# A change to a kernel

A Trainium2 kernel in Tile. Each change is traced through the code before it is run; then its result is given, and at the end why.

## The inputs

From the reference program:

~~~python
D_MODEL = 1024
BATCH = 1
SEQ = 1024
DEPTH = 1
MEM_LEN = 256
MIX_W = 512
N_BRANCH = 3
S5_GROUP_CH = 16
S5_GROUPS = MIX_W // S5_GROUP_CH
S5_STATE = 64
GLA_HEADS = 4
GLA_DK = 64
GLA_DV = 128
GLA_GATE_RANK = 16
GLA_TAU = 16.0
GLA_CHUNK = 64
ATT_GROUPS = ((128, 1), (512, 4), (2048, 16))
ATT_HEADS_PER_GROUP = 4
N_ATT_HEADS = ATT_HEADS_PER_GROUP * len(ATT_GROUPS)
ATT_HEAD_DIM = MIX_W // ATT_HEADS_PER_GROUP
ATT_BLOCK = 128
ALIBI_MAX_EXP = 8.0
X_HEADS = 4
X_HEAD_DIM = D_MODEL // X_HEADS
D_FF = 4 * D_MODEL
RMS_EPS = 1e-6
PROJ_WIDTHS = (MIX_W,
               GLA_HEADS * GLA_DK,
               GLA_HEADS * GLA_DK,
               GLA_HEADS * GLA_DV,
               GLA_GATE_RANK,
               GLA_HEADS * GLA_DV,
               N_ATT_HEADS * ATT_HEAD_DIM,
               N_ATT_HEADS * ATT_HEAD_DIM,
               N_ATT_HEADS * ATT_HEAD_DIM,
               N_BRANCH * D_MODEL)
D_IN = sum(PROJ_WIDTHS)
~~~

The reference program's inputs, by name, type and shape:

~~~text
x: float32 [1, 1024, 1024]
mem: float32 [1, 256, 1024]
g_mix: float32 [1, 1024]
w_in: float32 [1, 1024, 9744]
s5_a_re: float32 [1, 32, 64]
s5_a_im: float32 [1, 32, 64]
s5_log_step: float32 [1, 32]
s5_b_re: float32 [1, 32, 64, 16]
s5_b_im: float32 [1, 32, 64, 16]
s5_c_re: float32 [1, 32, 16, 64]
s5_c_im: float32 [1, 32, 16, 64]
s5_d: float32 [1, 512]
w_glu: float32 [1, 512, 512]
b_glu: float32 [1, 512]
w_gla_gate: float32 [1, 16, 256]
b_gla_gate: float32 [1, 256]
g_gla_out: float32 [1, 128]
w_branch: float32 [1, 3, 512, 1024]
w_out: float32 [1, 1024, 1024]
g_mem: float32 [1024]
g_cross: float32 [1, 1024]
w_xq: float32 [1, 1024, 1024]
w_xkv: float32 [1, 1024, 2048]
w_xo: float32 [1, 1024, 1024]
g_mlp: float32 [1, 1024]
w_up: float32 [1, 1024, 4096]
w_down: float32 [1, 4096, 1024]
g_final: float32 [1024]
~~~

## The kernel

This version passes the check below. Parts that the changes do not touch are left out, as marked.

~~~python
import math
from contextlib import ExitStack
import numpy as np
import concourse.bass as bass
import concourse.tile as tile
from concourse import mybir
F32 = mybir.dt.float32
F32R = mybir.dt.float32r
U8 = mybir.dt.uint8
AF = mybir.ActivationFunctionType
ALU = mybir.AluOpType
AX = mybir.AxisListType
PSUM = bass.MemoryType.PSUM
DRAM = bass.MemoryType.DRAM
P = 128
D = 1024
SEQ = 1024
NT = SEQ // P
KD = D // P
FF = 4096
MEM = 256
EPS = 1e-6
C_U, C_GQ, C_GK, C_GV, C_LR, C_AQ, C_AK, C_AV, C_GT = 0, 512, 768, 1024, 1536, 2064, 3600, 5136, 6672
LEVELS = (64, 32, 16, 8, 4, 2, 1)
DIL = (1, 4, 8)
L5 = 8
NCH = SEQ // L5
MW = 5
QS_POOL = 0
PR_ACT = 0
NI = 6
N_WARM = 14
GV_AT = 1
DEF2 = 4
OUT = (NT, P, KD, P)
NWAIT = 2
NSUB = 2
S5_SAVED = {"GTr": [4, 128], "GTi": [4, 128], "CLr": [576], "CLi": [576], "Tz": [8, 128], "ctab": [516], "stab": [516]}
MAGIC = 12582912.0
PI2 = (6.28125, 0.0019350051879882812, 2 * math.pi - 6.28125 - 0.0019350051879882812)
PI_IN = float(np.nextafter(np.float32(math.pi), np.float32(0)))
RATE = {"s5prep": 0.5, "s5a": 0.9, "gprep": 0.7, "gla": 1.0, "s5b": 1.0, "att": 0.8, "merge": 0.7, "tail": 1.8, "loadx": 0.1, "cross": 2.0, "cross2": 2.0, "norm1": 0.8, "norm2": 1.8, "yb": 0.8}
GLA_PRE = (0, 2, 4, 6, 8)
GLA_L0 = 4
GLA_SP = 2
GLA_LV = (0, 2, 4, 6)
GLA_OUT = (0, 2, 4, 5, 7, 9)
GLA_O1 = 4
GLA_PER = 16
GATES_EARLY = [(1, j) for j in range(4)] + [(0, j) for j in range(4)] + [(2, 0)]
MARKS = []
class Sides:
    def __init__(self):
        self.live = []
    def add(self, gen, rate):
        s = [gen, rate, 0.0]
        self.live.append(s)
        return s
    def tick(self, w=1.0):
        for s in list(self.live):
            s[2] += s[1] * w
            while s[2] >= 1.0 and s in self.live:
                s[2] -= 1.0
                self._step(s)
    def _step(self, s):
        try:
            next(s[0])
        except StopIteration:
            self.live.remove(s)
    def finish(self, s):
        while s in self.live:
            self._step(s)
def body(tc, I, out, dbg=None, stop=None):
    nc = tc.nc
    PE, V, S, G, SP = nc.tensor, nc.vector, nc.scalar, nc.gpsimd, nc.sync
    es = ExitStack()
    uid = [0]
    def T(pool, shape, tag, dt=F32, bufs=None):
        uid[0] += 1
        return pool.tile(shape, dt, tag=tag, name=f"{tag}_{uid[0]}", bufs=bufs)
    def tap(name, ap):
        if dbg is not None and name in dbg:
            SP.dma_start(dbg[name], ap)
    def pool(name, **kw):
        return tc.tile_pool(name=name, bufs=1, **kw)
    def open_pool(name, **kw):
        cm = pool(name, **kw)
        p = cm.__enter__()
        return p, lambda: cm.__exit__(None, None, None)
# ... lines 90 to 93 left out
    pm = es.enter_context(tc.tile_pool(name="pm", bufs=3, space=PSUM))
    pq = es.enter_context(tc.tile_pool(name="pq", bufs=5, space=PSUM))
    dr = es.enter_context(tc.tile_pool(name="dr", bufs=1, space=DRAM))
    es.enter_context(tc.manual_schedule())
    def mtile(shape):
        return T(pm, shape, "m")
    def qtile(shape):
        return T(pq, shape, "q")
    def tt(eng, o, a, b, op):
        return eng.tensor_tensor(out=o, in0=a, in1=b, op=op)
    def mul(o, a, b, eng=None):
        return tt(eng or V, o, a, b, ALU.mult)
    def add(o, a, b, eng=None):
        return tt(eng or V, o, a, b, ALU.add)
    def sub(o, a, b, eng=None):
        return tt(eng or V, o, a, b, ALU.subtract)
    def ts(o, a, s1, op0, s2=None, op1=None, eng=None):
        kw = {} if op1 is None else dict(op1=op1)
        return (eng or V).tensor_scalar(out=o, in0=a, scalar1=s1, scalar2=s2, op0=op0, **kw)
    def stt(o, a, s, b, op0, op1):
        return V.scalar_tensor_tensor(out=o, in0=a, scalar=s, in1=b, op0=op0, op1=op1)
    def act(o, a, f, **kw):
        return S.activation(o, a, f, **kw)
    def f(ap):
        return ap.bitcast(F32)
    def split(hi, lo, src):
        S.copy(hi, src)
        sub(lo, src, f(hi))
    last = [""]
    def mark(nm):
        if dbg is not None:
            MARKS.append((nm, last[0]))
    def mm(o, l, r, start=True, stop=True):
        i = PE.matmul(o, l, r, start=start, stop=stop)
        last[0] = i.ins.name if hasattr(i, 'ins') else getattr(i, 'name', '')
    npool, close_n = open_pool("n0", side="right")
    xs = []
    def p0_x(t, q):
        x = T(npool, [P, KD, P], "x", bufs=4)
        q.dma_start(x, I["x"][t])
        xs.append(x)
    p0_x(0, SP)
    gv = T(cst, [P, 5, KD], "gv")
    G.dma_start(gv, I["c_g"])
    ident = T(cst, [P, P], "ident")
    S.dma_start(ident, I["c_ident"])
    lmask = T(cst, [P, 7 * 64], "lmask", U8)
    mhalf = T(cst, [P, 8], "mhalf")
    V.memset(mhalf, -0.5)
# ... lines 143 to 149 left out
    def tr(o, a):
        n = a.shape[0]
        PE.transpose(o, a, ident[:n, :n])
    A_hi = T(slot, [P, KD * SEQ], "A_hi", F32R)
    A_lo = T(slot, [P, KD * SEQ], "A_lo", F32R)
    H = [a.rearrange("p (k n) -> p k n", k=KD) for a in (A_hi, A_lo)]
    H2 = [a.rearrange("p (h k n) -> p h k n", h=2, k=KD) for a in (A_hi, A_lo)]
    sides = Sides()
    state = {}
    blocks = []
    def plan(src):
        blocks.append(src if isinstance(src, list) else [src])
    def kp(ap):
        return ap.rearrange("(k p) c -> p k c", p=P)
    w_in = I["w_in"]
    def win(c0, n=256):
        plan(kp(w_in[:, c0:c0 + n]))
    for j in range(2):
        win(C_LR + 264 * j, 264)
    for c in (C_U, C_U + 256, C_GQ, C_GK):
        win(c)
    for i, (n, j) in enumerate(GATES_EARLY):
        if i == GV_AT:
            win(C_GV)
# ... lines 174 to 193 left out
    NB = FF // 256
# ... lines 195 to 199 left out
    HB = 1056
    class Stream:
        def __init__(self):
            self.i = 0
            self.n_load = 0
            self.raw = []
            self.hl = {}
            self.todo = []
            for x in range(3):
                if x == 2:
                    p0_x(1, SP)
                self.load()
            p0_x(2, SP)
            self.begin(0)
        def load(self):
            i, half = divmod(self.n_load, 2)
            self.n_load += 1
            if i >= len(blocks):
                return
            src = blocks[i]
            k, c = src[0].shape[1], sum(x.shape[2] for x in src)
            r = T(wp, [P, HB], "raw", bufs=3)
            v = r[:, :k // 2 * c].rearrange("p (k c) -> p k c", k=k // 2)
            a = 0
            for x in src:
                SP.dma_start(v[:, :, a:a + x.shape[2]], x[:, half * (k // 2):(half + 1) * (k // 2), :])
                a += x.shape[2]
            self.raw.append(r)
        def begin(self, i):
            if i >= len(blocks):
                return
            src = blocks[i]
            k, c = src[0].shape[1], sum(x.shape[2] for x in src)
            hi = T(wp, [P, 2 * HB], "whi", F32R, bufs=2)
            lo = T(wp, [P, 2 * HB], "wlo", F32R, bufs=2)
            self.hl[i] = (hi, lo, k, c)
            n = k * c
            for q in range(4):
                self.todo.append((hi[:, q * n // 4:(q + 1) * n // 4], lo[:, q * n // 4:(q + 1) * n // 4], q, n // 4))
        def tick(self):
            if self.todo:
                hi, lo, q, n = self.todo.pop(0)
                a = (q % 2) * n
                split(hi, lo, self.raw[0][:, a:a + n])
                if q % 2:
                    self.raw.pop(0)
                    self.load()
        def next(self, ahead=True):
            i = self.i
            self.i += 1
            while self.todo:
                self.tick()
            if ahead:
                self.begin(i + 1)
            hi, lo, k, c = self.hl.pop(i)
            return [x[:, :k * c].rearrange("p (k c) -> p k c", k=k) for x in (hi, lo)]
    ws = Stream()
    clock = [0.0, 0]
    TICK = 1280.0
    late = []
    def defer(fn, n=1):
        late.append((clock[1] + n, fn))
    def flush():
        while late:
            late.pop(0)[1]()
    def spend(ns):
        clock[0] += ns
        while clock[0] >= TICK:
            clock[0] -= TICK
            clock[1] += 1
            while late and late[0][0] <= clock[1]:
                late.pop(0)[1]()
            if clock[1] % 2 == 0:
                ws.tick()
            sides.tick()
    def gemm(ps, lhs, rhs, K):
        for k in range(K):
            lh, ll = lhs(k)
            rh, rl = rhs(k)
            n = 1
            for d in rh.shape[1:]:
                n *= d
            ns = max(107.0, n / 2.4)
            mm(ps, lh, rh, start=(k == 0), stop=False)
            mm(ps, lh, rl, start=False, stop=False)
            mm(ps, ll, rh, start=False, stop=(k == K - 1))
            if k < K - 1:
                spend(3 * ns)
        clock[0] += 3 * ns
    def both(fn):
        return lambda k: (fn(0, k), fn(1, k))
    def rstd(r, ss, n, width):
        ts(r, ss, 1.0 / n, ALU.mult, EPS, ALU.add, eng=G)
        tt(G, r, r, mhalf[:, :width], ALU.pow)
    def root_a(ss):
        n = ss[0].shape[1] // P
        ps = qtile([P, 4])
        for t in range(n):
            for i, a in enumerate(ss):
                mm(ps[:, t:t + 1], a[:, t * P:(t + 1) * P], ones[:, 0:1], start=(i == 0), stop=(i == len(ss) - 1))
        r = T(ev, [P, 4], "rs4", bufs=3)[:, :n]
        ts(r, ps[:, :n], EPS, ALU.add)
        tt(G, r, r, mhalf[:, :n], ALU.pow)
        return r
    def root_b(r, dg):
        n = r.shape[1]
        dg = dg.rearrange("p (t n) -> p t n", n=P)
        mul(dg, ident.unsqueeze(1).to_broadcast([P, n, P]), r.unsqueeze(2).to_broadcast([P, n, P]))
        ps = qtile([P, n * P])
        mm(ps, ones, dg.rearrange("p t n -> p (t n)"))
        return ps
    def tile_sq(p, x):
        sq = T(p, [P, KD, P], "sq", bufs=1 if p is not npool else 2)
        act(sq, x, AF.Square, scale=1.0 / 32)
        red = T(p, [P, P], "red", bufs=2)
        V.tensor_reduce(out=red, in_=sq.rearrange("p k n -> p n k"), op=ALU.add, axis=AX.X)
        return red
    def tile_scale(x, rs, g):
        for k in range(KD):
            stt(x[:, k, :], x[:, k, :], g[:, k:k + 1], rs, ALU.mult, ALU.mult)
    def tile_split(dst, x, t):
        for q in range(2):
            k = slice(4 * q, 4 * q + 4)
            split(dst[0][:, k, t * P:(t + 1) * P], dst[1][:, k, t * P:(t + 1) * P], x[:, k, :])
    gin, close_gin = open_pool("gin")
    gob = T(gin, [P, P], "gob")
    lm32 = T(npool, [P, 7 * 64], "lm32")
    wg = T(gin, [16, 256], "wg")
    bg = T(gin, [P, 2], "bg")
    hs = {}
    def p0_a(t):
        hs[t] = tile_sq(npool, xs[t])
    def p0_m(t):
        hs[t] = root_a([hs[t]])
    def p0_r(t):
        hs[t] = root_b(hs[t], T(npool, [P, P], "rs", bufs=2))
    def p0_s(t):
        tile_scale(xs[t], hs.pop(t), gv[:, 0])
    def p0_b(t):
        tile_split(H, xs[t], t)
    RG_d = T(dr, [P, NT, 512], "RG_d")
    U_d = T(dr, [P, 32, L5, 16], "U_d")
    GT_d = T(dr, [3, KD, P, SEQ], "GT_d")
    YB_d = [T(dr, [P, 4, SEQ], f"YB_d{x}", F32R) for x in range(2)]
    M1_d = T(dr, [KD, P, SEQ], "M1_d")
    s5_d = {n: [T(dr, [P] + w, f"{n}_d{q}") for q in range(4)] for n, w in S5_SAVED.items()}
    LR = T(gin, [P, NT, 16], "LR")
    def r_evac(j, t, ps):
        c0, n = (16, 248) if j == 0 else (0, 264)
        d0 = 0 if j == 0 else 248
        if j == 0:
            S.copy(LR[:, t, :], ps[:, 0:16])
        sg = T(ev, [P, 512], "e1", bufs=2)[:, :n]
        act(sg, ps[:, c0:c0 + n], AF.Sigmoid)
        rg = T(ev, [P, 512], "e2", bufs=2)[:, :n]
        mul(rg, ps[:, c0:c0 + n], sg)
        a = 0
        while a < n:
            b = min(n, a + P - (d0 + a) % P)
            o = (d0 + a) % P
            mul(rg[:, a:b], rg[:, a:b], gob[:, o:o + b - a], eng=G)
            a = b
        SP.dma_start(RG_d[:, t, d0:d0 + n], rg)
    rho = T(cst, [P, 16], "rho")
    def s5a(p, prm):
        N = 16
        def t_(n=N):
            return T(p, [P, n], f"s5t{uid[0]}")
        are, aim, lst, dD, i32, Br, Bi, Cr, Ci = prm
        yield
        D0 = T(p, [32, N, 16], "D0")
        mul(D0, dD.unsqueeze(2).to_broadcast([32, N, 16]), i32.unsqueeze(1).to_broadcast([32, N, 16]))
        step, er, th = t_(), t_(), t_()
        act(step, lst, AF.Exp)
# ... lines 374 to 382 left out
        n_, a_, b_ = t_(), t_(), t_()
        ts(n_, th, 1.0 / (2 * math.pi), ALU.mult, MAGIC, ALU.add)
        ts(n_, n_, MAGIC, ALU.subtract)
        stt(a_, n_, -PI2[0], th, ALU.mult, ALU.add)
        stt(a_, n_, -PI2[1], a_, ALU.mult, ALU.add)
        stt(a_, n_, -PI2[2], a_, ALU.mult, ALU.add)
        ts(a_, a_, PI_IN, ALU.min, -PI_IN, ALU.max)
        sn, cs = t_(), t_()
        act(sn, a_, AF.Sin)
        act(b_, a_, AF.Abs)
        yield
        ts(b_, b_, -1.0, ALU.mult, math.pi / 2, ALU.add)
        act(cs, b_, AF.Sin)
        yield
# ... lines 397 to 409 left out
        mul(x2, m1, aim)
        sub(ci, x1, x2)
        mul(ci, ci, dn)
        yield
        tmp1, tmp2 = T(p, [P, N, 4], "pw1"), T(p, [P, N, 4], "pw2")
        def cmul(dst, a, b, n):
            d, s1, s2 = slice(*dst), slice(*a), b
            w = [P, N, n]
            br = PWr[:, :, s2:s2 + 1].to_broadcast(w)
            bi = PWi[:, :, s2:s2 + 1].to_broadcast(w)
            t1, t2 = tmp1[:, :, :n], tmp2[:, :, :n]
            mul(t1, PWr[:, :, s1], br)
            mul(t2, PWi[:, :, s1], bi)
            sub(PWr[:, :, d], t1, t2)
            mul(t1, PWr[:, :, s1], bi)
            mul(t2, PWi[:, :, s1], br)
            add(PWi[:, :, d], t1, t2)
# ... lines 427 to 446 left out
        r2c, r2s, rc, rs = t_(), t_(), t_(), t_()
# ... lines 448 to 460 left out
        for qd in range(4):
# ... lines 462 to 465 left out
            def lamB(o, a, b, eng):
                mul(o, a[:, js, 7::-1].unsqueeze(3).to_broadcast(w4),
                    b[:, js, :].unsqueeze(2).to_broadcast(w4), eng=eng)
# ... lines 469 to 489 left out
            def lamC(o, a, b, eng):
                mul(o, a[:, js, :].unsqueeze(3).to_broadcast(w9),
                    b[:, js, :].unsqueeze(2).to_broadcast(w9), eng=eng)
            ct = T(p, [P, 4, 9, 16], "ct", bufs=2)
            lamC(CLr, PWr, Cr, V)
            lamC(ct, PWi, Ci, G)
            yield
            sub(CLr, CLr, ct)
            ct = T(p, [P, 4, 9, 16], "ct", bufs=2)
            lamC(CLi, PWr, Ci, V)
            lamC(ct, PWi, Cr, G)
            yield
            fl = lambda a: a.rearrange("p a b c -> p (a b c)")
            stt(fl(CLi), fl(CLi), -1.0, fl(ct), ALU.mult, ALU.subtract)
            G.dma_start(s5_d["CLr"][qd], fl(CLr))
            G.dma_start(s5_d["CLi"][qd], fl(CLi))
# ... lines 506 to 513 left out
            for s in range(L5):
                for x in range(2):
                    SP.dma_start(s5_d["Tz"][qd][s * 16:(s + 1) * 16, x::2, :],
                                 Kpad[x * 16:(x + 1) * 16, :, (7 - s) * 16:(7 - s) * 16 + 128])
            yield
# ... lines 519 to 522 left out
            V.tensor_copy(ctab[:, :, 1], rc[:, js])
            V.tensor_copy(stab[:, :, 1], rs[:, js])
            n = 1
            while n < NCH:
                d, a = slice(n + 1, 2 * n + 1), slice(1, n + 1)
                wb = [P, 4, n]
                bc, bs = (x[:, :, n:n + 1].to_broadcast(wb) for x in (ctab, stab))
                mul(ctab[:, :, d], ctab[:, :, a], bc)
                mul(x1[:, :, :n], stab[:, :, a], bs)
                sub(ctab[:, :, d], ctab[:, :, d], x1[:, :, :n])
                mul(stab[:, :, d], ctab[:, :, a], bs)
                mul(x1[:, :, :n], stab[:, :, a], bc)
# ... lines 535 to 544 left out
    def late_loads():
        G.dma_start(gob, I["g_gla_out"].partition_broadcast(P))
        yield
        G.dma_start(lm32, I["c_lmask"])
        G.dma_start(wg, I["w_gla_gate"])
        G.dma_start(bg, I["b_gla_gate"])
        yield
        G.dma_start(s5prm[0], I["s5_a_re"])
        G.dma_start(s5prm[1], I["s5_a_im"])
        yield
        for x in range(2):
            G.dma_start(s5prm[2][x * 64:(x + 1) * 64, :], I["s5_log_step"][x].partition_broadcast(64))
        yield
        G.dma_start(s5prm[3], I["s5_d"])
        G.dma_start(s5prm[4], I["c_id16"])
        yield
        for i, nm in enumerate(("s5_b_re", "s5_b_im", "s5_c_re", "s5_c_im")):
            G.dma_start(s5prm[5 + i], I[nm])
            yield
    lload = late_loads()
    wps = mtile([P, 512])
    for i in range(N_WARM):
        mm(wps[:, :P], ones, ones)
    p0_a(0)
    p0_m(0)
    p0_r(0)
    p0_s(0)
    ws.tick()
    ws.tick()
    p0_x(3, SP)
    p0_b(0)
    ws.tick()
    ws.tick()
    w01 = [ws.next()]
    p0_a(1)
    p0_m(1)
    p0_r(1)
    p0_s(1)
    ws.tick()
    ws.tick()
    p0_a(2)
    p0_m(2)
    def p1_gemm(t, j):
        w = w01[j]
        ps = mtile([P, 264])
        gemm(ps, both(lambda x, k: H[x][:, k, t * P:(t + 1) * P]), both(lambda x, k: w[x][:, k, :]), KD)
        r_evac(j, t, ps)
    next(lload)
    for t in range(NT):
        p1_gemm(t, 0)
        if t == 0:
            w01.append(ws.next(ahead=False))
        if t + 3 < NT:
            p0_a(t + 3)
        if t + 3 < NT:
            p0_m(t + 3)
        if t + 2 < NT:
            p0_r(t + 2)
        if t + 1 < NT:
            p0_b(t + 1)
        if t + 2 < NT:
            p0_s(t + 2)
        if t + 4 < NT:
            p0_x(t + 4, SP)
        if t < NI:
            p1_gemm(t, 1)
        next(lload, None)
    ws.begin(2)
    for _ in lload:
        pass
    V.tensor_copy(lmask, lm32)
    close_n()
    s5ap, close_s5a = open_pool("s5a", side="right")
    sd_s5a = sides.add(s5a(s5ap, s5prm), RATE["s5prep"])
    for t in range(NI, NT):
        for _ in range(4 // (NT - NI)):
            ws.tick()
        p1_gemm(t, 1)
    tap("hT_hi", f(A_hi))
    def fm(w, evac, rhs, nf=2, nh=2, K=KD, width=512, mid=None):
        for h in range(nh):
            for fi in range(nf):
                if h == 1 and fi == 0 and mid is not None:
                    mid()
                ps = mtile([P, width])
                gemm(ps, both(lambda x, k: w[x][:, k, fi * P:(fi + 1) * P]), both(lambda x, k: rhs(x, k, h)), K)
                evac(fi, h, ps)
    def fmH(w, evac):
        fm(w, evac, lambda x, k, h: H[x][:, k, h * 512:(h + 1) * 512])
    def tm(w, evac, lhs, n=256, K=KD, nt=NT, pre=None):
        for t in range(nt):
            if pre is not None:
                pre(t)
            ps = mtile([P, n])
            gemm(ps, both(lambda x, k: lhs(x, k, t)), both(lambda x, k: w[x][:, k, :]), K)
            evac(t, ps)
    alt = [0]
    def cp(o, a):
        alt[0] ^= 1
        if alt[0]:
            S.copy(o, a)
        else:
            V.tensor_copy(o, a)
    def s5b(p, GH):
        got = [{} for _ in range(5)]
        def load(qd, names):
            if qd > 3:
                return
            for n in names:
                two = n in ("Ut", "ctab", "stab")
                t = got[qd][n] = T(p, [P, 8, P] if n == "Ut" else [P] + S5_SAVED[n], n, bufs=2 if two else 1)
                G.dma_start(t, U_d[:, 8 * qd:8 * qd + 8].rearrange("p g s c -> p g (s c)") if n == "Ut" else s5_d[n][qd])
# ... lines 657 to 661 left out
        for qd in range(4):
# ... lines 663 to 673 left out
            SS = []
            for l in ("GTr", "GTi"):
                o = qtile([P, 4, P])
                for j in range(4):
                    for x in range(2):
                        mm(o[x * 64:(x + 1) * 64, j, :], cur[l][:, j, x * 64:(x + 1) * 64], Ug[:, 2 * j + x, :])
                SS.append(o)
                yield
            Sr, Si = SS
# ... lines 683 to 691 left out
            mul(Vi, Si, c1)
            sub(Vi, Vi, vb)
            yield
            load(qd + 1, ("GTr", "GTi"))
            for v in (Vr, Vi):
                for j in range(4):
                    V.tensor_tensor_scan(out=v[:, j, :], data0=rho[:, j0 + j:j0 + j + 1].to_broadcast([P, NCH]),
                                         data1=v[:, j, :], initial=0.0, op0=ALU.mult, op1=ALU.add)
                yield
            load(qd + 1, ("ctab", "stab"))
# ... lines 702 to 716 left out
            CL = [cur[n].rearrange("p (a b) -> p a b", a=4) for n in ("CLr", "CLi")]
# ... lines 718 to 738 left out
    def gla_prep(p, B):
        LRT = [T(ev, [16, 512], "e1", bufs=2) for q in range(2)]
# ... lines 741 to 780 left out
    def gla(p, B, GQ, GK, GV):
# ... lines 782 to 785 left out
        def tpair(tp, base):
            sl = slice(tp * 256, (tp + 1) * 256)
            b, q_, k_ = B[:, :, sl], GQ[:, :, sl], GK[:, :, sl]
            s = {}
            def at(tick, fn):
                ev_list.append((base + tick, len(ev_list), fn))
            def e0():
                s["Qe"] = T(p, [P, 2, 256], "Qe", bufs=2)
                s["Ke"] = T(p, [P, 2, 256], "Ke")
                s["dp"] = T(ev, [P, 512], "e1", bufs=2).rearrange("p (h n) -> p h n", h=2)
                act(s["Qe"], b, AF.Exp, scale=1.0 / 16)
                bb = b.rearrange("p h (t n) -> p h t n", n=P)
                sub(s["Ke"].rearrange("p h (t n) -> p h t n", n=P), bb[:, :, :, P - 1:P].to_broadcast([P, 2, 2, P]), bb)
                mul(s["dp"], q_, k_, eng=G)
            def e1():
                mul(s["Qe"], s["Qe"], q_)
                act(s["Ke"], s["Ke"], AF.Exp, scale=1.0 / 16)
            def e2():
                Ke = s["Ke"]
                mul(Ke[:, 1, :], Ke[:, 1, :], k_[:, 1, :], eng=G)
                mul(Ke[:, 0, :], Ke[:, 0, :], k_[:, 0, :])
            def e3():
                s["dg"] = dg = qtile([P, 4, 2])
                pst = s["pst"] = qtile([P, 4, P])
                for t in range(2):
                    for hp in range(2):
                        mm(dg[:, t * 2 + hp, :], s["dp"][:, hp, t * P:(t + 1) * P], hsum)
                for t in range(2):
                    for hp in range(2):
                        tr(pst[:, t * 2 + hp, :], s["Ke"][:, hp, t * P:(t + 1) * P])
            def e4():
                s["KeT"] = T(p, [P, 4, P], "KeT", bufs=2)
                S.copy(s["KeT"], s["pst"])
                s["ST"] = T(p, [P, 8, P], "ST", bufs=2)
                mul(s["ST"], s["dg"].rearrange("p a x -> p (a x)").unsqueeze(2).to_broadcast([P, 8, P]),
                    ident.unsqueeze(1).to_broadcast([P, 8, P]))
            for i, fn in enumerate((e0, e1, e2, e3, e4)):
                at(GLA_PRE[i], fn)
            def level(li, Hh, l0):
# ... lines 825 to 827 left out
                def ea():
                    E = r["E"] = T(p, [P, 2, 256], "E", bufs=2)
                    ev_ = r["ev"] = E.rearrange("p h (b x n) -> p h b x n", x=2, n=Hh)
                    ref = bv[:, :, :, 0, Hh - 1:Hh].to_broadcast([P, 2, nb, Hh])
                    sub(ev_[:, :, :, 1, :], bv[:, :, :, 1, :], ref, eng=G)
                    sub(ev_[:, :, :, 0, :], ref, bv[:, :, :, 0, :])
                    act(E, E, AF.Exp, scale=1.0 / 16)
                def eb():
                    E = r["E"]
                    Kt = r["Kt"] = T(p, [P, 2, 256], "Kt", bufs=2)
                    Qt = r["Qt"] = gla_st["Qt"][li % 2]
                    mul(Kt[:, 1, :], E[:, 1, :], k_[:, 1, :], eng=G)
                    mul(Kt[:, 0, :], E[:, 0, :], k_[:, 0, :])
                    for x in range(2):
                        o = slice(x * 64, (x + 1) * 64)
                        qv = q_.rearrange("p h (b x n) -> p h b x n", x=2, n=Hh)[o, :, :, 1, :]
                        mul(Qt[o, :, x, :].rearrange("p h (b n) -> p h b n", n=Hh), r["ev"][o, :, :, 1, :], qv)
                def ec():
                    ps = r["pl"] = qtile([P, 8, 64])
                    for t in range(2):
                        for hp in range(2):
                            a = t * 2 + hp
                            mm(ps[:, 2 * a:2 * a + 2, :], r["Kt"][:, hp, t * P:(t + 1) * P],
                               r["Qt"][:, hp, :, t * 64:(t + 1) * 64])
                def ed():
                    n1 = 64 // Hh
                    V.copy_predicated(
                        s["ST"].rearrange("p h (b x n) -> p h b x n", x=2, n=Hh)[:, :, :, 1, :],
                        lmask[:, li * 64:(li + 1) * 64].rearrange("p (b n) -> p b n", n=Hh).unsqueeze(1).to_broadcast([P, 8, n1, Hh]),
                        r["pl"].rearrange("p h (b n) -> p h b n", n=Hh))
# ... lines 858 to 865 left out
                def oa():
                    po = r["po"] = qtile([P, 4, P])
                    for hp in range(2):
                        mm(po[:, 2 * hp:2 * hp + 2, :], s["Qe"][:, hp, t * P:(t + 1) * P], St[:, hp, :, :], stop=False)
                        for h in (2 * hp, 2 * hp + 1):
                            mm(po[:, h, :], s["ST"][:, t * 4 + h, :], GV[:, tg, h * P:(h + 1) * P], start=False, stop=(h % 2 == 1))
                    pu = r["pu"] = qtile([P, 2, P])
                    for hp in range(2):
                        for x in range(2):
                            h = 2 * hp + x
                            mm(pu[x * 64:(x + 1) * 64, hp, :], s["KeT"][:, t * 2 + hp, x * 64:(x + 1) * 64], GV[:, tg, h * P:(h + 1) * P])
                def ob():
                    rg = r["rg"] = T(p, [P, 512], "rg")
                    SP.dma_start(rg, RG_d[:, tg, :])
                    for hp in range(2):
                        for x in range(2):
                            o = slice(x * 64, (x + 1) * 64)
                            stt(St2[o, hp, x, :], St[o, hp, x, :], eEnd[o, hp, tg:tg + 1], r["pu"][o, hp, :], ALU.mult, ALU.add)
                    st = r["st"] = T(ev, [P, 8], "gst", bufs=2)
                    jk = T(ev, [P, 512], "e1", bufs=2)
                    for h in range(4):
                        act(jk[:, h * P:(h + 1) * P], r["po"][:, h, :], AF.Square, accum_out=st[:, h:h + 1])
                    rstd(st[:, 4:8], st[:, 0:4], P, 4)
                def oc():
                    o1 = r["o1"] = T(ev, [P, 4, P], "e2", bufs=2)
                    mul(o1, r["po"], r["st"][:, 4:8].unsqueeze(2).to_broadcast([P, 4, P]))
                def od():
                    o2 = r["o1"].rearrange("p h d -> p (h d)")
                    mul(o2, o2, r["rg"], eng=G)
                def oe():
                    pt = r["pt"] = qtile([P, 4, P])
                    for h in range(4):
                        tr(pt[:, h, :], r["o1"][:, h, :])
                def of():
                    hi = T(p, [P, 4, P], "sp_hi", F32R)
                    lo = T(p, [P, 4, P], "sp_lo", F32R)
                    split(hi, lo, r["pt"])
                    for x, y in enumerate((hi, lo)):
                        G.dma_start(YB_d[x][:, :, tg * P:(tg + 1) * P], y)
# ... lines 905 to 913 left out
        for tick, _, fn in ev_list:
# ... lines 915 to 918 left out
    def u_evac(j):
        ub = T(gin, [P, 16, L5, 16], "GK" if j else "GQ")
        def fn(s, ps):
            cp(ub[:, :, s, :], ps.rearrange("p (g c) -> p g c", c=16))
            if s == L5 - 1:
                SP.dma_start(U_d[:, 16 * j:16 * (j + 1)], ub)
        return fn
# ... lines 926 to 929 left out
    GQ = T(gin, [P, 2, SEQ], "GQ")
    GK = T(gin, [P, 2, SEQ], "GK")
    GV = T(gin, [P, NT, 512], "GV")
    GB = T(gin, [P, 2, SEQ], "B")
    fmH(ws.next(), lambda fi, h, ps: act(GQ[:, fi, h * 512:(h + 1) * 512], ps, AF.Copy, scale=0.125))
    fmH(ws.next(), lambda fi, h, ps: S.copy(GK[:, fi, h * 512:(h + 1) * 512], ps))
    def gate_evac(n, j):
        def fn(fi, h, ps):
            o = T(ev, [P, 512], "e3", bufs=3)
            cp(o, ps)
            SP.dma_start(GT_d[n, 2 * j + fi, :, h * 512:(h + 1) * 512], o)
        return fn
# ... lines 942 to 951 left out
    def p2():
# ... lines 953 to 958 left out
        GH = state["GH"] = [T(ghp, [P, 4, SEQ], f"GH{x}", F32R) for x in range(2)]
# ... lines 960 to 975 left out
    YA = [T(ypool, [P, 4, SEQ], f"YA{x}", F32R) for x in range(2)]
    def glu_evac(fi, h, ps):
        sl = slice(h * 512, (h + 1) * 512)
        sg = T(ev, [P, 512], "e1", bufs=2)
        act(sg, ps, AF.Sigmoid, bias=bgl[:, fi:fi + 1])
        y = T(ev, [P, 512], "e2", bufs=2)
        add(y, f(GH[0][:, fi, sl]), f(GH[1][:, fi, sl]))
        mul(y, y, sg)
        defer(lambda: split(YA[0][:, fi, sl], YA[1][:, fi, sl], y))
    fm(ws.next(), glu_evac, lambda x, k, h: GH[x][:, k, h * 512:(h + 1) * 512], nf=4, K=4)
    tap("YA_hi", f(YA[0]))
    def yb_load():
        for k in range(4):
            for x in range(2):
                G.dma_start(GH[x][:, k, :], YB_d[x][:, k, :])
                yield
# ... lines 992 to 994 left out
    LOOK = 3
    def branch(n, j, Y, src, dst, sig=None):
        flush()
        seq = [(fi, h) for h in range(2) for fi in range(4)]
# ... lines 999 to 1027 left out
    def dst0(fi, h, ps, lg, m):
        m0 = state["m0", fi, h] = T(ypool, [P, 512], "m0", bufs=8)
        mul(m0, ps, lg)
    def dst1(j):
        def dst(fi, h, ps, lg, m):
            o = T(ev, [P, 512], "e2", bufs=2)
            mul(o, ps, lg)
            add(o, o, state["m0", fi, h], eng=G)
            SP.dma_start(M1_d[4 * j + fi, :, h * 512:(h + 1) * 512], o)
        return dst
# ... lines 1038 to 1050 left out
    def perm(ap, d):
        return ap if d == 1 else ap.rearrange("p (r m) -> p m r", r=d)
    def nat(ap, d):
        return ap if d == 1 else ap.rearrange("p (m r) -> p m r", r=d)
# ... lines 1055 to 1080 left out
        def stB(h, b):
            pr, kb, n = res[h, b]
            ps = qtile([P, 2, P])
            for i in range(n):
                tr(ps[:, i, :], pr[:, i * P:(i + 1) * P])
            pt = T(apool, [P, 2, P], "pt", bufs=2)
            S.copy(pt[:, :n, :], ps[:, :n, :])
            res[h, b] = (pt, kb, n)
        def stC(h, b):
            pt, kb, n = res.pop((h, b))
            if b % 4 == 0:
                oacc[0] = qtile([P, 512])
            po = oacc[0][:, (b % 4) * P:(b % 4 + 1) * P]
            for i in range(n):
                mm(po, v[:, kb + i, h * P:(h + 1) * P], pt[:, i, :], start=(i == 0), stop=(i == n - 1))
            if b % 4 == 3:
                cp(O[:, h, (b - 3) * P:(b + 1) * P], oacc[0])
# ... lines 1098 to 1112 left out
    def merge(ip, O):
# ... lines 1114 to 1116 left out
        for g in range(3):
            d = DIL[g]
            L = T(opool, [16, 2, P], f"L{g}")
# ... lines 1120 to 1131 left out
        N = [16, P]
# ... lines 1133 to 1136 left out
        def nv(g, w):
            d = DIL[g]
            return Lt[g][:, w, :] if d == 1 else Lt[g][:, w, :].rearrange("a (r m) -> a m r", r=d)
        def nn(t, g):
            d = DIL[g]
            return t if d == 1 else t.rearrange("a (m r) -> a m r", r=d)
# ... lines 1143 to 1160 left out
        def wload(u):
            h, c = units[u]
            wbs[u] = []
            for g in range(3):
                w = T(opool, [P, 256], f"wb{g}", bufs=2)
                SP.dma_start(w, W_d[ip][g][h * 8 + 2 * c:h * 8 + 2 * c + 2, :].rearrange("a n -> (a n)").partition_broadcast(P))
                wbs[u].append(w)
# ... lines 1168 to 1176 left out
            def ov(g):
                d = DIL[g]
                return O[g][:, h, :].rearrange("p (r m) -> p m r", r=d)[:, c * (256 // d):(c + 1) * (256 // d), :]
# ... lines 1180 to 1187 left out
    QS = -(float(P) ** -0.5)
    def att_side(ip, g, h, q, k, v, O, Os, st):
        yield from att(ip, g, h, q, k, v, O, st)
# ... lines 1191 to 1195 left out
    for ip in range(2):
        Os_prev, Os = Os, []
        for g in range(3):
            d = DIL[g]
            st = T(apool, [P, 2, 2, 8], "st", bufs=2)
            def qk_block(h):
# ... lines 1202 to 1205 left out
                qk = T(apool, [P, 2, SEQ], "qk", bufs=2)
                def fn(fi, h, ps):
                    if d == 1:
                        o, i_ = qk[:, fi, h * 512:(h + 1) * 512], ps
                    else:
                        m = 512 // d
                        o = qk[:, fi, :].rearrange("p (r m) -> p r m", r=d)[:, :, h * m:(h + 1) * m]
                        i_ = ps.rearrange("p (m r) -> p r m", r=d)
                    if fi:
                        cp(o, i_)
                    else:
                        act(o, i_, AF.Copy, scale=QS)
                fmH(ws.next(), fn)
                return qk
            def vl(x, kk, b):
                if g == 0:
                    return H[x][:, kk, b * P:(b + 1) * P]
                if g == 1:
                    r, bb = b // 2, b % 2
                    return H[x][:, kk, bb * 512 + r:(bb + 1) * 512:4]
                return H[x][:, kk, b::8]
            qk = qk_block(0)
            if prev is not None:
                sides.finish(prev)
                if g == 0:
                    sd_mg = sides.add(merge(ip - 1, Os_prev), RATE["merge"])
            v = T(apool, [P, NT, 256], "av")
            tm(ws.next(), lambda b, ps: cp(v[:, b, :], ps), vl)
            if sd_mg is not None and g > 0:
                sides.finish(sd_mg)
            O = T(o0pool if g == 0 else opool, [P, 2, SEQ], f"O{g}", bufs=2 if g == 0 else 1)
            Os.append(O)
            if g == 0:
                O0s.append(O)
            prev = sides.add(att_side(ip, g, 0, qk[:, 0, :], qk[:, 1, :], v, O, None, st), RATE["att"])
            qk = qk_block(1)
# ... lines 1242 to 1245 left out
    def load_x(X):
        for t in range(NT):
            S.dma_start(X[:, t], I["x"][t])
            yield
    def p4():
# ... lines 1251 to 1253 left out
        xp, state["close_x"] = open_pool("xp")
        state["X"] = X = T(xp, [P, NT, KD, P], "X")
        state["sd_x"] = sides.add(load_x(X), RATE["loadx"])
        yield from merge(1, Os)
# ... lines 1258 to 1260 left out
        YC = state["YC"] = [T(yp, [P, 4, SEQ], f"YC{x}", F32R) for x in range(2)]
        for h in range(2):
            for k in range(4):
                sl = slice(h * 512, (h + 1) * 512)
                split(YC[0][:, k, sl], YC[1][:, k, sl], O0s[k // 2][:, k % 2, sl])
                if k % 2:
                    yield
        close_o0()
    sd_mg = sides.add(p4(), RATE["tail"])
    for j in (1, 2, 3):
        fmH(ws.next(), gate_evac(2, j))
    while "YC" not in state:
        sides._step(sd_mg)
    mark("br2")
    YC, X, close_y, close_x = (state[x] for x in ("YC", "X", "close_y", "close_x"))
    tap("YC_hi", f(YC[0]))
    def m_src(j):
        def src(fi, h):
            m = T(ev, [P, 512], f"e{1 + fi % 2}", bufs=2)
            SP.dma_start(m, M1_d[4 * j + fi, :, h * 512:(h + 1) * 512])
            return m
        return src
    def dst2(j):
        def dst(fi, h, ps, lg, m):
            mul(lg, ps, lg)
            add(m, lg, m, eng=G)
            defer(lambda: split(H2[0][:, h, 4 * j + fi, :], H2[1][:, h, 4 * j + fi, :], m), DEF2)
        return dst
    for j in range(2):
        branch(2, j, YC, m_src(j), dst2(j))
    sides.finish(sd_mg)
    sides.finish(state["sd_x"])
    flush()
    tap("MG_hi", f(A_hi))
    close_y()
    mark("w_out")
    kvpool, close_kv = open_pool("kv")
    KT = [T(kvpool, [P, 4, MEM], f"kv{x}") for x in range(2)]
    VM = [T(kvpool, [P, D], f"kv{2 + x}") for x in range(2)]
    mpool, close_m = open_pool("mem")
    MT = [T(mpool, [P, KD, MEM], f"MT{x}", F32R) for x in range(2)]
    def mem_norm():
        for t in range(2):
            x = T(mpool, [P, KD, P], "x")
            G.dma_start(x, I["mem"][t])
            yield
            red = tile_sq(mpool, x)
            yield
            rs = root_a([red])
            yield
            yield
            rs = root_b(rs, red)
            yield
            tile_scale(x, rs, gv[:, 1])
            yield
            tile_split(MT, x, t)
            yield
    sd_mem = sides.add(mem_norm(), 0.2)
    SCN = 1.0 / 32
    def tn(ap):
        return ap.rearrange("p (t n) -> p t n", n=P)
    def residual(a, b, d, ps, SS):
        c = X[:, a // P:b // P, d, :]
        add(c, c, tn(ps))
        if d == 0:
            act(tn(SS[:, a:b]), c, AF.Square, scale=SCN)
            return
        q = T(ev, [P, 512], "e3", bufs=3)[:, :b - a]
        act(tn(q), c, AF.Square, scale=SCN)
        add(SS[:, a:b], SS[:, a:b], q, eng=G)
    def res_gemm(nb, pieces, rhs, SS, last, ready=None):
        for j in range(nb):
            w = ws.next()
            for pi, (a, b) in enumerate(pieces):
                for fi in range(2):
                    if j == 0 and ready is not None:
                        ready(pi, fi)
                    ps = mtile([P, b - a])
                    gemm(ps, both(lambda x, k: w[x][:, k, fi * P:(fi + 1) * P]), both(lambda x, k: rhs(x, k, pi)), KD)
                    residual(a, b, 2 * j + fi, ps, SS)
                if j == nb - 1:
                    last(pi)
    def norms(pieces, SS, RS, g, got):
        for pi, (a, b) in enumerate(pieces):
            while got["in"] <= pi:
                yield
            for _ in range(NWAIT):
                yield
            rs = root_a([SS[:, a:b]])
            yield
            yield
            rs = root_b(rs, SS[:, a:b])
            yield
            S.copy(RS[:, a:b], rs)
            for d in range(KD):
                h = T(ev, [P, 512], f"e{1 + d % 2}", bufs=2)[:, :b - a]
                stt(tn(h), X[:, a // P:b // P, d, :], g[:, d:d + 1], tn(RS[:, a:b]), ALU.mult, ALU.mult)
                o = slice(a % 512, a % 512 + b - a)
                hi, lo = (x[:, a // 512, d, o] for x in H2)
                S.copy(hi, h)
                sub(lo, h, f(hi), eng=G if d % NSUB else V)
                yield
            got["out"] = pi + 1
    HALVES = [(0, 512), (512, 1024)]
    THIRDS = [(0, 512), (512, 768), (768, 1024)]
    def got_piece(got):
        def fn(pi):
            got["in"] = pi + 1
        return fn
    SS1 = T(mpool, [P, SEQ], "SS")
    RS1 = T(mpool, [P, SEQ], "RS")
    got1 = {"in": 0, "out": 0}
    sd_n = sides.add(norms(HALVES, SS1, RS1, gv[:, 2], got1), RATE["norm1"])
    res_gemm(4, HALVES, lambda x, k, pi: H2[x][:, pi, k, :], SS1, got_piece(got1))
    sides.finish(sd_mem)
    mark("norm1")
    mark("xkv")
    for j in range(4):
        fm(ws.next(), lambda fi, h, ps: cp(KT[j // 2][:, 2 * (j % 2) + fi, :], ps), lambda x, k, h: MT[x][:, k, :], nh=1, width=MEM)
    for j in range(4):
        tm(ws.next(), lambda t, ps: cp(VM[t][:, 256 * j:256 * (j + 1)], ps),
           lambda x, k, t: MT[x][:, k, t * P:(t + 1) * P], nt=2)
    close_m()
# ... lines 1384 to 1386 left out
    QX = [T(cpool, [P, 8, 512], f"qx{x}") for x in range(2)]
    OX = []
    SC = 1.0 / 16
    cross = {"done": 0}
    def cross_attention():
        units = [(p, h) for p in range(4) for h in range(4)]
        KS = [a[:, :8 * MEM].rearrange("p (k m) -> p k m", k=8) for a in (A_hi, A_lo)]
        VS = [a[:, 8 * MEM:16 * MEM].rearrange("p (t d) -> p t d", t=2) for a in (A_hi, A_lo)]
        qs, sc, pr_, pt_, po_ = {}, {}, {}, {}, {}
        def ksplit(h):
            split(*(x[:, 2 * h:2 * h + 2, :] for x in KS), KT[h // 2][:, 2 * (h % 2):2 * (h % 2) + 2, :])
        def vsplit(n):
            t, c = n % 2, slice(n // 2 * 512, n // 2 * 512 + 512)
            split(*(x[:, t, c] for x in VS), VM[t][:, c])
        def qsplit(u):
            if u >= len(units):
                return
            p, h = units[u]
            t = T(kvpool, [P, 2, 2, MEM], f"kv{u % 3}", F32R)
            hi, lo = t[:, 0], t[:, 1]
            q = QX[p // 2][:, 2 * h:2 * h + 2, p % 2 * 256:(p % 2 + 1) * 256]
            (G if QS_POOL else S).tensor_copy(hi, q) if QS_POOL else S.copy(hi, q)
            sub(lo, q, f(hi), eng=G)
            qs[u] = (hi, lo)
        def cA(u):
            p, h = units[u]
            qh, ql = qs.pop(u)
            ps = qtile([P, 2, MEM])
            for t in range(2):
                for i in range(2):
                    a = slice(t * P, (t + 1) * P)
                    kh, kl = (x[:, 2 * h + i, :] for x in KS)
                    mm(ps[:, t, :], qh[:, i, a], kh, start=(i == 0), stop=False)
                    mm(ps[:, t, :], qh[:, i, a], kl, start=False, stop=False)
                    mm(ps[:, t, :], ql[:, i, a], kh, start=False, stop=(i == 1))
            sc[u] = ps
        def cS(u):
            ps = sc[u]
            st = T(ev, [P, 4, 2], "cst", bufs=4)
            V.tensor_reduce(out=st[:, 0, :], in_=ps, op=ALU.max, axis=AX.X)
            ts(st[:, 1, :], st[:, 0, :], -SC, ALU.mult)
            sc[u] = ps, st
        def cE(u):
            ps, st = sc.pop(u)
            pr = T(ev, [P, 2, MEM], "e3", bufs=3)
            for t in range(2):
                act(pr[:, t, :], ps[:, t, :], AF.Exp, scale=SC, bias=st[:, 1, t:t + 1], accum_out=st[:, 2, t:t + 1])
            pr_[u] = pr, st
        def cS2(u):
            pr, st = pr_[u]
            V.reciprocal(st[:, 3, :], st[:, 2, :])
            for t in range(2):
                if PR_ACT:
                    act(pr[:, t, :], pr[:, t, :], AF.Copy, scale=st[:, 3, t:t + 1])
                else:
                    ts(pr[:, t, :], pr[:, t, :], st[:, 3, t:t + 1], ALU.mult)
        def cB(u):
            pr, _ = pr_.pop(u)
            ps = qtile([P, 2, 256])
            for i in range(2):
                for t in range(2):
                    tr(ps[:, i, t * P:(t + 1) * P], pr[:, t, i * P:(i + 1) * P])
            pt_[u] = [T(ev, [P, 2, 256], nm, F32R, bufs=n) for nm, n in (("e2", 2), ("e1", 2))]
            split(*pt_[u], ps)
        def cC(u):
            p, h = units[u]
            ph, pl = pt_.pop(u)
            po = qtile([P, 2, 256])
            for dd in range(2):
                for i in range(2):
                    vh, vl = (x[:, i, h * 256 + dd * P:h * 256 + (dd + 1) * P] for x in VS)
                    mm(po[:, dd, :], vh, ph[:, i, :], start=(i == 0), stop=False)
                    mm(po[:, dd, :], vh, pl[:, i, :], start=False, stop=False)
                    mm(po[:, dd, :], vl, ph[:, i, :], start=False, stop=(i == 1))
            po_[u] = po
# ... lines 1462 to 1488 left out
        yield
        def stage(fn, u):
            if 0 <= u < len(units):
                fn(u)
# ... lines 1493 to 1504 left out
    def begin_cross():
        cross["side"] = sides.add(cross_attention(), RATE["cross"])
# ... lines 1507 to 1510 left out
    def ready(pi, fi):
        cross["side"][1] = RATE["cross2"]
        while cross["done"] < (2, 3, 4)[pi]:
            sides._step(cross["side"])
        if pi == 0 and fi == 0:
            mark("xo")
# ... lines 1517 to 1519 left out
    def last_xo(pi):
        if pi == 0:
            state["sd_n2"] = sides.add(norms(THIRDS, SS2, T(kvpool, [P, SEQ], "kv0"), gv[:, 3], got2), RATE["norm2"])
        got2["in"] = pi + 1
# ... lines 1524 to 1531 left out
    def up(j):
        a = [T(fpool, [P, 2, SEQ], f"ac{x}", F32R, bufs=2) for x in range(2)]
        def evac(fi, h, ps):
            r = T(ev, [P, 512], "e1", bufs=2)
            act(r, ps, AF.Relu)
            mul(r, r, r)
            sl = slice(h * 512, (h + 1) * 512)
            defer(lambda: split(a[0][:, fi, sl], a[1][:, fi, sl], r))
        fm(ws.next(), evac, lambda x, k, h: H2[x][:, h, k, :],
           mid=(lambda: sides.finish(sd_n2)) if j == 0 else None)
        acts[j] = a
    SS3 = T(kvpool, [P, SEQ], "kv1")
    RS3 = T(kvpool, [P, SEQ], "kv2")
    def store(t, q, n, eng):
        k = slice(q, q + n)
        eng.dma_start(out[t][:, k, :], X[:, t, k, :])
# ... lines 1548 to 1601 left out
def _consts():
# ... lines 1603 to 1623 left out
    return {"c_ident": np.eye(P, dtype=np.float32), "c_lmask": lm.reshape(P, 7 * 64), "c_bias": bias,
            "c_id16": np.tile(np.eye(16, dtype=np.float32), (2, 1))}
def _layout(inp):
    a = {k: np.asarray(v) for k, v in inp.items()}
    sq = {k: (v[0] if v.shape[0] == 1 else v) for k, v in a.items()}
    for k in ("s5_a_re", "s5_a_im"):
        sq[k] = sq[k].reshape(16, 128).T
    sq["s5_log_step"] = sq["s5_log_step"].reshape(16, 2).T
    for k in ("s5_b_re", "s5_b_im"):
        sq[k] = sq[k].reshape(16, 128, 16).transpose(1, 0, 2)
    for k in ("s5_c_re", "s5_c_im"):
        sq[k] = sq[k].reshape(16, 2, 16, 64).transpose(1, 3, 0, 2).reshape(128, 16, 16)
# ... lines 1636 to 1639 left out
        sq[k] = sq[k].reshape(-1, P, KD, P).transpose(0, 3, 2, 1)
# ... lines 1641 to 1643 left out
def kernel(**inputs):
# ... lines 1645 to 1648 left out
    for name, a in _layout(inputs).items():
        arrays[f"in_{name}_dram"] = a
        args[name] = nc.dram_tensor(f"in_{name}_dram", a.shape, mybir.dt.from_np(a.dtype), kind="ExternalInput").ap()
    out = nc.dram_tensor("out_0_dram", OUT, F32, kind="ExternalOutput").ap()
# ... lines 1653 to 1657 left out
~~~

## The check

Each version is built for the chip and then run in the instruction-level simulator with its race detector on. The run must end, and the outputs must be finite and agree with the reference within bounds. A version can fail by a data race, a semaphore race, a deadlock, NaN or inf, wrong values, a read of memory that it has not written, or a refusal by the build. The simulator fills memory that was never written with NaN and refuses most reads of bytes that still belong to an earlier tile. Tile gives a tile its slot at its first write; tiles of one tag take their slots in the order in which the code first writes them, while other ready work may be reordered; a deadlock over slots is found when the kernel is built. The race detector takes semaphore waits and drains, with what follows from them, as order. Queue order serves between TensorE's matmuls and transposes, except in the row-tile case below; on another engine it does not order a compute instruction's write after an earlier compute instruction's read, whatever the distance. It also counts as data races, when nothing orders them, two engines on one PSUM bank and 32-partition quadrant, reads included; two matmuls from different row tiles of one tiling mode into one bank and quadrant; and two Pool instructions in which different Q7 cores both read or both write the same 16 partitions, the cores being counted from each operand's start partition. A wait on an engine's compute instruction covers its earlier compute instructions. Most reads of SBUF or PSUM bytes last written under another tensor's name are refused, padding included.

## Change 1, to the kernel above

~~~diff
--- before.py
+++ after.py
@@ -116,9 +116,9 @@
         return S.activation(o, a, f, **kw)
     def f(ap):
         return ap.bitcast(F32)
-    def split(hi, lo, src):
+    def split(hi, lo, src, eng=None):
         S.copy(hi, src)
-        sub(lo, src, f(hi))
+        sub(lo, src, f(hi), eng=eng)
     last = [""]
     def mark(nm):
         if dbg is not None:
@@ -236,11 +236,11 @@
             n = k * c
             for q in range(4):
                 self.todo.append((hi[:, q * n // 4:(q + 1) * n // 4], lo[:, q * n // 4:(q + 1) * n // 4], q, n // 4))
-        def tick(self):
+        def tick(self, eng=None):
             if self.todo:
                 hi, lo, q, n = self.todo.pop(0)
                 a = (q % 2) * n
-                split(hi, lo, self.raw[0][:, a:a + n])
+                split(hi, lo, self.raw[0][:, a:a + n], eng)
                 if q % 2:
                     self.raw.pop(0)
                     self.load()
@@ -308,15 +308,17 @@
         ps = qtile([P, n * P])
         mm(ps, ones, dg.rearrange("p t n -> p (t n)"))
         return ps
-    def tile_sq(p, x):
-        sq = T(p, [P, KD, P], "sq", bufs=1 if p is not npool else 2)
+    def tile_sq(p, x, g, n=1):
+        sq = T(p, [P, KD, P], "sq", bufs=n)
         act(sq, x, AF.Square, scale=1.0 / 32)
         red = T(p, [P, P], "red", bufs=2)
         V.tensor_reduce(out=red, in_=sq.rearrange("p k n -> p n k"), op=ALU.add, axis=AX.X)
+        mul(x, x, g.unsqueeze(2).to_broadcast([P, KD, P]), eng=G)
         return red
-    def tile_scale(x, rs, g):
-        for k in range(KD):
-            stt(x[:, k, :], x[:, k, :], g[:, k:k + 1], rs, ALU.mult, ALU.mult)
+    def tile_scale(x, rs):
+        for q in range(2):
+            c = x[:, 4 * q:4 * q + 4, :]
+            mul(c, c, rs.unsqueeze(1).to_broadcast([P, 4, P]))
     def tile_split(dst, x, t):
         for q in range(2):
             k = slice(4 * q, 4 * q + 4)
@@ -328,13 +330,13 @@
     bg = T(gin, [P, 2], "bg")
     hs = {}
     def p0_a(t):
-        hs[t] = tile_sq(npool, xs[t])
+        hs[t] = tile_sq(npool, xs[t], gv[:, 0], 2)
     def p0_m(t):
         hs[t] = root_a([hs[t]])
     def p0_r(t):
         hs[t] = root_b(hs[t], T(npool, [P, P], "rs", bufs=2))
     def p0_s(t):
-        tile_scale(xs[t], hs.pop(t), gv[:, 0])
+        tile_scale(xs[t], hs.pop(t))
     def p0_b(t):
         tile_split(H, xs[t], t)
     RG_d = T(dr, [P, NT, 512], "RG_d")
@@ -565,50 +567,50 @@
     wps = mtile([P, 512])
     for i in range(N_WARM):
         mm(wps[:, :P], ones, ones)
-    p0_a(0)
-    p0_m(0)
-    p0_r(0)
-    p0_s(0)
-    ws.tick()
-    ws.tick()
-    p0_x(3, SP)
-    p0_b(0)
-    ws.tick()
-    ws.tick()
-    w01 = [ws.next()]
-    p0_a(1)
-    p0_m(1)
-    p0_r(1)
-    p0_s(1)
-    ws.tick()
-    ws.tick()
-    p0_a(2)
-    p0_m(2)
     def p1_gemm(t, j):
         w = w01[j]
         ps = mtile([P, 264])
         gemm(ps, both(lambda x, k: H[x][:, k, t * P:(t + 1) * P]), both(lambda x, k: w[x][:, k, :]), KD)
         r_evac(j, t, ps)
+    p0_a(0)
+    ws.tick()
+    p0_m(0)
+    ws.tick()
+    p0_r(0)
+    p0_s(0)
+    p0_x(3, SP)
+    p0_b(0)
+    ws.tick()
+    ws.tick()
+    p0_a(1)
+    w01 = [ws.next()]
+    ws.tick()
+    ws.tick()
     next(lload)
+    gemms = []
     for t in range(NT):
-        p1_gemm(t, 0)
-        if t == 0:
+        gemms += [(t, j) for j in range(2 if t < NI else 1)]
+    plan1 = {}
+    def at(i, fn, t):
+        plan1.setdefault(max(i, 0), []).append((fn, t))
+    for t in range(1, NT):
+        c = min(gemms.index((t, 0)), 2 * NI) - (t > 2)
+        if t > 1:
+            at(c - 4, p0_a, t)
+        at(c - 2, p0_m, t)
+        at(c - 1, p0_r, t)
+        at(c - 1, p0_s, t)
+        at(c - 1, p0_b, t)
+        if t + 3 < NT:
+            at(c, lambda x: p0_x(x, SP), t + 3)
+    for i, (t, j) in enumerate(gemms):
+        for fn, x in plan1.get(i, []):
+            fn(x)
+        if i == 1:
             w01.append(ws.next(ahead=False))
-        if t + 3 < NT:
-            p0_a(t + 3)
-        if t + 3 < NT:
-            p0_m(t + 3)
-        if t + 2 < NT:
-            p0_r(t + 2)
-        if t + 1 < NT:
-            p0_b(t + 1)
-        if t + 2 < NT:
-            p0_s(t + 2)
-        if t + 4 < NT:
-            p0_x(t + 4, SP)
-        if t < NI:
-            p1_gemm(t, 1)
-        next(lload, None)
+        p1_gemm(t, j)
+        if j == 0:
+            next(lload, None)
     ws.begin(2)
     for _ in lload:
         pass
@@ -1304,14 +1306,14 @@
             x = T(mpool, [P, KD, P], "x")
             G.dma_start(x, I["mem"][t])
             yield
-            red = tile_sq(mpool, x)
+            red = tile_sq(mpool, x, gv[:, 1])
             yield
             rs = root_a([red])
             yield
             yield
             rs = root_b(rs, red)
             yield
-            tile_scale(x, rs, gv[:, 1])
+            tile_scale(x, rs)
             yield
             tile_split(MT, x, t)
             yield
~~~

### Trace

1. The diff, in order.
- `split` and `Stream.tick`: optional `eng`, passed to `sub`.
- `tile_sq`: parameters `g, n`; tag "sq" gets `bufs=n`; new Pool multiply of `x` [P,8,128] in place by the gain.
- `tile_scale`: eight `stt` calls become two V multiplies of [P,4,128] by the PSUM tile `rs`.
- `p0_a`, `p0_s`: new arguments.
- Phase 0/1 start: `p1_gemm` is defined earlier; the order of ticks and stages changes; the loop becomes a list `gemms` with a table `plan1`. Tags: "x" (4 slots), "red", "sq", "rs" (2 each), "rs4" (3), "q", "m", "raw", "whi", "wlo".
- `mem_norm`: gain now goes to `tile_sq`, in pool `mpool`.

2. `eng`. Every printed call leaves it None, and `tt(eng or V, ...)` turns that into V. No instruction changes.

3. Is the mean square still taken on ungained data? `act(sq, x, AF.Square, ...)` is written before `mul(x, x, g..., eng=G)`. The Pool write follows the ScalarE read of the same tile in program order, so Tile's access tracking puts a wait there. `red` comes from `sq`, which the multiply leaves alone. The result is (x*g)*rs, equal to the old `stt` product order. Values hold.

4. Is the Pool operand legal? `gv[:, 0]` is [P,8]; `unsqueeze(2)` makes [P,8,1], broadcast to [P,8,128]. All operands are in SBUF and start at partition 0, so each Q7 core stays on its own 16 partitions. `gv` is written by `G.dma_start(gv, I["c_g"])` before the first `p0_a`; the tracked dependency makes the multiply wait for that DMA.

5. Is the V operand legal? `root_b` returns `qtile([P, n*P])` with n=1, so [P,128]; `unsqueeze(1)` broadcasts to [P,4,128]. One input is SBUF and one PSUM. The Trainium skill's PSUM page allows VectorE at most one PSUM tensor input, and here there is exactly one. q=0 covers k 0..3 and q=1 covers 4..7, so all eight are scaled. The writer of the bank is the matmul in `root_b`, tracked by Tile.

6. Table by hand. `NI` is 6, so `gemms` is (0,0),(0,1),...,(5,0),(5,1),(6,0),(7,0): indices 0 to 13. c for t=1..7: 2, 4, 5, 7, 9, 11, 11. The t=6 value is 12-1; t=7 is min(13,12)-1.
- 0: m1, a2
- 1: r1 s1 b1, a3
- 2: x4, m2
- 3: r2 s2 b2, m3, a4
- 4: x5, r3 s3 b3
- 5: x6, m4, a5
- 6: r4 s4 b4
- 7: x7, m5, a6, a7
- 8: r5 s5 b5
- 9: m6, m7
- 10: r6 s6 b6, r7 s7 b7
No entry lies above 13, so none is dropped.

7. Does `xs[t]` exist when used? `xs` is filled by append: 0 before the stream, 1 and 2 inside `Stream.__init__`, 3 before the loop, then 4,5,6,7 at indices 2,4,5,7. a4 at 3, a5 at 5 and a6 at 7 come later. a7 shares index 7 with x7: the t=4 trip inserts x7 before the t=7 trip inserts a7, so x7 runs first. Closed by `plan1.setdefault(...).append(...)` keeping insertion order.

8. Slots of "x". x4 reuses x0's slot, whose last reader b0 precedes the loop. x5 (index 4) follows b1 (1). x6 (5) follows b2 (3). x7 (7) follows b3 (4). Each wait on SP points to work written earlier, so no cycle forms.

9. Slots of "red". a2 comes after m1. At index 1 red2 and red3 live, filling two slots. a4 at 3 follows m2 and m3. a5 follows m4. a6 and a7 at 7 follow m5 and fill both slots; m6 and m7 then read them. Never a third live tile. "sq" is consumed within its own `tile_sq`.

10. "rs4" has 3 slots: at most r6 and r7 live together. "rs": dg6 is read by its matmul before dg7 and beyond. "q" has 5 banks: at index 9 two small tiles, at 10 one result at a time before its `p0_s`. PSUM stays at 3+5 banks.

11. Does any GEMM read H too early? b0 is before index 0; b1 at 1 for gemm 2; b2 at 3 for 4; b3 at 4 for 6; b4 at 6 for 8; b5 at 8 for 10; b6 and b7 at 10 for 12 and 13. Planned functions run before `p1_gemm(t, j)` in the trip. Closed.

12. Stream. `begin(0)` queues 4 quarters; two ticks around `p0_m(0)` and two after `p0_b(0)` empty them, and `next()` returns block 0 and begins 1. Two ticks do half of block 1, gemm 0 may tick more, and at i==1 `ws.next(ahead=False)` drains the rest before gemm (0,1) reads `w01[1]`. `raw` is popped and reloaded in the same sequence as before, at 3 slots. `begin(2)` follows (7,0), the last reader of `w01[0]`, so block 2 can take that slot while (6,1) and (7,1) read `w01[1]`.

13. `lload`: one `next` before the loop loads `gob` before the first `r_evac`; one per j==0 GEMM gives eight more, as before. `lm32` arrives before the copy to `lmask`. `close_n` comes after index 10's last use of npool.

14. Names. Body-level `at`, `c`, `fn`, `x` are new or rewritten; `tpair` defines its own `at`, and printed lambdas bind their own `x`. `gemms.index((t, 0))` finds every t.

15. `mem_norm`: `tile_sq(mpool, x, gv[:, 1])` gives "sq" one slot as before. `red` is reused as `dg` after `root_a` has read it; Tile orders that write. The second `x` load waits on `tile_split` of the first, written earlier. The trips still number the same yields.

16. Weighing. No value, slot, order or operand rule breaks. The riskiest new access is the Pool in-place write of `x` between ScalarE's square and V's scaling. It is closed by being written after `act(sq, x, ...)` on the tracked tile, with `tile_scale` later still. The second is a7 beside x7 at index 7, closed by insertion order. The forecast is a pass.

Verdict before the run: it passes the check (chance of passing: 94 in 100).

### Result

The version passed the check.

## Why change 1 passed

A near version read memory that it had not written, or went out of bounds:

~~~text
RuntimeError: Attempt to read data for sbuf tensor gob_18_114 (id: 23) accessed memory that's uninitialized
~~~

From that version to this one:

~~~diff
--- before.py
+++ after.py
@@ -587,4 +587,5 @@
     ws.tick()
     ws.tick()
+    next(lload)
     gemms = []
     for t in range(NT):
~~~

The easiest thing to lose in the rebuilt start was the lone `next(lload)` ahead of the GEMM list. `late_loads` is a generator, and its first step issues `G.dma_start(gob, I["g_gla_out"].partition_broadcast(P))`. The first GEMM, (0,0), ends in `r_evac`, which runs `mul(rg[:, a:b], rg[:, a:b], gob[:, o:o + b - a], eng=G)`. Inside the loop `next(lload, None)` stands after `p1_gemm(t, j)`, so only the call before the loop writes `gob` ahead of that read.

The near version differs by exactly that line. Its first step of the generator comes after GEMM (0,0), and the run stopped on `gob_18_114` as uninitialized. The rule comes from the code and the message: Tile can order a read only after writes already traced, and a load written later in the program cannot feed it.

The table holds too. c is 2, 4, 5, 7, 9, 11, 11 for t=1 to 7, so every `p0_b` precedes its GEMM: b6 and b7 fall at index 10, for GEMMs 12 and 13. Tile 7 is loaded at index 7 before its `p0_a` there. The in-place Pool multiply by the gain is written after the square and before `tile_scale`, on tracked tiles.

On a chip. No chip run of this version is shown, and a pass in the simulator leaves that open.

The trace in hindsight. The forecast was right. Step 13 closed the place where the near version broke: "one `next` before the loop loads `gob` before the first `r_evac`". Step 16 did not rank it among the risky accesses. Steps 6 and 11 carry the schedule, and their indices recount correctly, as do the slot counts of steps 8 to 10. The pass settles, for the simulator only, the doubts about the Pool multiply, the PSUM broadcast operand and the shared index 7. Step 14 checks names in the printed lines only.

To carry over. When a prologue that steps a load generator is reordered, find the first reader of each tile the generator loads and check that enough `next` calls stand before it in program order.
